# A change to a kernel

A Trainium2 kernel in raw Bass. Each change is traced through the code before it is run; then its result is given, and at the end why.

## The inputs

From the reference program:

~~~python
D_MODEL = 1024
BATCH = 1
SEQ = 256
DEPTH = 2
N_A_LAYERS = DEPTH // 2
N_B_LAYERS = DEPTH - N_A_LAYERS
PLE_DIM = 256
DN_ALPHA = (2.0 * DEPTH) ** 0.25
DN_BETA = (8.0 * DEPTH) ** -0.25
NORM_EPS = 1e-5
ML_HEADS = 8
ML_QK_DIM = D_MODEL // (2 * ML_HEADS)
ML_V_DIM = D_MODEL // ML_HEADS
ML_CHUNK = 64
ML_Q_END = ML_HEADS * ML_QK_DIM
ML_K_END = 2 * ML_HEADS * ML_QK_DIM
ML_V_END = ML_K_END + ML_HEADS * ML_V_DIM
ML_I_END = ML_V_END + ML_HEADS
ML_F_END = ML_I_END + ML_HEADS
ML_IN_COLS = ML_F_END + D_MODEL
MLA_HEADS = 8
MLA_NOPE_DIM = 128
MLA_ROPE_DIM = 64
MLA_V_DIM = 128
MLA_KV_RANK = 256
MLA_Q_RANK = 384
ROPE_THETA = 10000.0
ATTN_BLOCK = 128
PEER_HEADS = 8
PEER_N_KEYS = 128
PEER_N_EXPERTS = PEER_N_KEYS * PEER_N_KEYS
PEER_KEY_DIM = 256
PEER_HALF = PEER_KEY_DIM // 2
PEER_TOPK = 16
PEER_BLOCK = 128
DEPTH_2 = 1
RET_HEADS = 4
RET_QK_DIM = 128
RET_V_DIM = 256
RET_CHUNK = 128
RET_QK_W = RET_HEADS * RET_QK_DIM
RET_V_W = RET_HEADS * RET_V_DIM
def setup_inputs(seed=0):
    out = dict(first_inputs(seed))
    for name, value in second_inputs(seed + 1).items():
        if name != "x":
            out[name + "_2"] = value
    return out
def setup_inputs(seed=0):
    import zlib
    import numpy as np
    out = dict(_drawn_inputs(seed))
    spreads = {}
    factors = {'kv_norm_g': 4.924, 'b_q_norm_g': 6.532, 'na_rel_bias_2': 8.0, 'ffn2_post_norm_2': 3.654}
    for name, (base, spread) in spreads.items():
        noise = np.random.default_rng([zlib.crc32(name.encode()), seed]).standard_normal(out[name].shape)
        drawn = base * np.exp(spread * noise) if base else spread * noise
        out[name] = __import__('jax').numpy.asarray(drawn.astype(out[name].dtype))
    for name, factor in factors.items():
        out[name] = (out[name] * factor).astype(out[name].dtype)
    return out
~~~

## The kernel

This version passes the check below. Parts that the changes do not touch are left out, as marked.

~~~python
from contextlib import ExitStack
import numpy as np
import concourse.bass as bass
from concourse import mybir
P = 128
D = 1024
T = 256
TB = T // P
KC = D // P
RING = 4
BODY = 8
F32 = mybir.dt.float32
# ... lines 13 to 21 left out
DN_ALPHA = (2.0 * LAYERS) ** 0.25
# ... lines 23 to 32 left out
GATE_ROWS = [slice(0, H8), slice(32, 32 + H8)]
GATE_WIDTH = 32 + H8
KV_RANK, ROPE, Q_RANK = 256, 64, 384
LATENTS = KV_RANK + ROPE + Q_RANK
MLA_SCALE = (128 + 64) ** -0.5
TOPK = 16
# ... lines 39 to 47 stand in the diff
NA_SCALE = 64 ** -0.5
FF_TILES = 2816 // P
PEER_TILES = [("wq", 16), ("keys", 2), ("u", EXPERT_TILES), ("ple_proj", 2), ("v", EXPERT_TILES), ("ple_gate", 8)]
# ... lines 51 to 68 left out
    out, at = {}, 0
# ... lines 70 to 85 left out
        out += [((name, "out", h - 1), 1)] if h else []
        out += [((name, "probs", h), 1)]
    return out + [((name, "out", H8 - 1), 1)]
# ... lines 89 to 102 stand in the diff
    [("gates", 1), ("a_qk", 8), ("gate_cols", 1)]
    + attention_order("ml", ["decay", "scores"], ["out"])
    + turn("ml_out") + turn("ln0_0") + peer_slots(0) + turn("ln0_1") + turn("x1")
# ... lines 106 to 113 left out
SPLIT_STAGES = {"a_qk", "a_v", "a_og", "a_out", "b_out", "wq0", "u0", "v0", "ple_gate0", "kv_q_down", "wq1", "u1", "v1", "ple_gate1", "ffn1_in", "ffn1_out",
# ... lines 115 to 117 left out
TILE_NAMES = [name for name, n in STREAM for _ in range(n)]
TURNED_STAGES = ("a_out", "wq0", "ple_gate0", "kv_q_down", "wq1", "ple_gate1", "ffn1_in", "rqk", "ret_out", "mix_out",
                 "ffn2_in")
# ... lines 121 to 127 stand in the diff
        for j in range(n if name in SPLIT_STAGES else 0):
            k = int(low_on_pool(name, j))
            done[k] += 1
# ... lines 131 to 133 left out
SLOT = starts(SLOT_ORDER)
SECOND = starts([(name, n - (FIRST_GROUP if name in ("u0", "u1") else 0)) for name, n in STREAM
                 if name in ("wq0", "u0", "wq1", "u1", "ffn1_in", "nqk", "ffn2_in")])
# ... lines 137 to 140 left out
def program(nc, a, out):
    with ExitStack() as ctx:
        def sbuf(name, shape, dt=F32):
            return ctx.enter_context(nc.sbuf_tensor(name, shape, dt))
        def sem(name):
            return ctx.enter_context(nc.semaphore(name))
# ... lines 147 to 149 left out
        big = sbuf("big", [P, EXPERT_TILES * T])
        X = sbuf("X", [P, TB, D])
# ... lines 152 to 155 left out
        SC = sbuf("SC", [P, 4096])
        tops = sbuf("tops", [P, 1024])
        ident = sbuf("ident", [P, P])
        iota = sbuf("iota", [P, P])
# ... lines 160 to 166 left out
        def shaped(v, *shape):
            if len(shape) == 1:
                return v
            names = "abcd"[:len(shape)]
            return v.rearrange(f"p ({' '.join(names)}) -> p {' '.join(names)}",
                               **{k: s for k, s in zip(names, shape)})
        def buf(at, *shape):
            return shaped(big[:, at:at + int(np.prod(shape))], *shape)
        BK = 2048
        acc = ps[:, 0:4, :]
        def acc_rows(tb):
            return ps[:, 2 * tb:2 * tb + 2, :].rearrange("p a b -> p (a b)")
# ... lines 179 to 193 stand in the diff
        latent_diag = shaped(tops[:, 0:512], TB, 2, P)
        TV = shaped(tops[:, 0:512], TB, 2 * H8, TOPK)
        TI = shaped(tops[:, 512:1024].bitcast(U32), TB, 2 * H8, TOPK)
        TIf = shaped(ps[:, 1, :], TB, 2 * H8, TOPK)
        firsts = shaped(ps[:, 2, :], TB, 2 * H8, TOPK)
        FI = shaped(SC[:, 2048:2304].bitcast(U32), TB, H8, TOPK)
        halves = [SC[:, 2304 + k * T:2304 + (k + 1) * T].bitcast(U32) for k in range(2)]
        HL = shaped(ps[:, 0, :], 2, TB, H8, TOPK)
        FV = shaped(SC[:, 3328:3584], TB, H8, TOPK)
        route_index = [shaped(tops[:, k * T:(k + 1) * T], TB, H8, TOPK) for k in range(2)]
# ... lines 204 to 219 left out
        staged = sem("staged")
        x_hi_ready = sem("x_hi_ready")
        xt_split = sem("xt_split")
        mla_out_hi = sem("mla_out_hi")
        na_out_hi = sem("na_out_hi")
        routes_here = sem("routes_here")
        routes_turned = sem("routes_turned")
        tile_landed = [sem(f"tile_landed{i}") for i in range(RING)]
        tiles_begun = sem("tiles_begun")
        slot_full = [sem(f"slot_full{i}") for i in range(4)]
        slot_moved = [sem(f"slot_moved{i}") for i in range(4)]
        acc_full = sem("acc_full")
        acc_moved = sem("acc_moved")
# ... lines 233 to 266 left out
        probs_ready = sem("probs_ready")
        logits_ready = sem("logits_ready")
# ... lines 269 to 278 stand in the diff
        inner_step = sem("inner_step")
        decay_wanted = sem("decay_wanted")
        stored = sem("stored")
        def tile_here(pe, i, turns=0):
# ... lines 283 to 289 left out
        def part_free(eng, i, turns=0):
# ... lines 291 to 295 left out
        def used(name):
            return slice(0, LATENTS if name == "kv_q_down" else D)
        def take_high(act, name, j, turns=0):
# ... lines 299 to 302 left out
        def low_here(eng, n, turns=0):
            on, count = LOW[n]
            eng.wait_ge(tiles_low[on], turns * BODY + count)
        def take_low(eng, name, j, turns=0):
# ... lines 307 to 309 left out
            eng.tensor_tensor(part(w_lo, i)[:, at], tile(i)[:, at], part(w_hi, i)[:, at], ALU.subtract
                              ).then_inc(tiles_low[LOW[n][0]], 1)
        def slot_free(pe, s, turns=0):
            if s >= 4:
                pe.wait_ge(slot_moved[s % 4], turns + s // 4)
        def slot_here(eng, s, turns=0):
            eng.wait_ge(slot_full[s % 4], turns + s // 4 + 1)
        def moved(eng, s, n=1):
            for k in range(max(s, s + n - 4), s + n):
                eng.wait_ge(slot_moved[k % 4], k // 4 + 1)
        def full(ins, s):
            return ins.then_inc(slot_full[s % 4], 1)
        def free(ins, s):
            return ins.then_inc(slot_moved[s % 4], 1)
# ... lines 324 to 330 left out
        def head_rows(h):
            return slice(64 * (h % 2), 64 * (h % 2) + 64)
        class Steps:
            def __init__(self, eng, s):
                self.eng, self.sem, self.n = eng, s, 0
            def __call__(self, ins):
                ins.then_inc(self.sem, 1)
                self.n += 1
            def wait(self):
                self.eng.wait_ge(self.sem, self.n)
# ... lines 341 to 414 left out
        CONSTS = [(ident[:], "ident"), (iota[:], "iota"), (ml_sel[0:H8], "ml_sel"), (ml_mask, "ml_mask"),
# ... lines 416 to 419 left out
        def _(sp):
# ... lines 421 to 429 left out
            def stream(name, w):
                n, j = w.shape[0], 0
                if n >= 3 * BODY:
                    for j in range(BODY):
                        load(name, w, j)
                    looped = LOOPED_U if name in ("u0", "u1") else n - n % BODY
                    with sp.Fori(1, looped // BODY, 1) as turns:
# ... lines 437 to 446 left out
            for tb in range(TB):
                for f in range(2):
                    at = slice(512 * f, 512 * f + 512)
# ... lines 450 to 453 left out
        def _(pool):
# ... lines 455 to 459 left out
            def load_rows(k, wait=None):
                if k:
                    pool.wait_ge(rows_used, k)
                if wait:
                    pool.wait_ge(*wait)
# ... lines 465 to 471 stand in the diff
                for j in range(BODY):
                    take_low(pool, name, j)
                with pool.Fori(1, LOOPED_U // BODY, 1) as turns:
                    for j in range(BODY):
                        take_low(pool, name, j, turns)
# ... lines 477 to 494 stand in the diff
                for f in range(2):
                    at = slice(512 * f, 512 * f + 512)
# ... lines 497 to 499 left out
            def sum_first(name, total, addend):
                n = SUM_TURNS.index(name)
                pool.wait_ge(products_here, 3 * n + 1)
                for f in range(2):
                    at = slice(512 * f, 512 * f + 512)
# ... lines 505 to 508 left out
            for layer in range(LAYERS):
# ... lines 510 to 512 left out
                load_rows(2 * layer + 1, (tiles_gated, tiles_with_gates(layer, EXPERT_TILES - 1)))
# ... lines 514 to 525 left out
            for dst, name in ((ret_cos, "ret_cos"), (ret_sin, "ret_sin"), (na_colmask, "na_colmask"),
                              (ret_logit, "ret_logit"), (ret_up, "ret_up"), (ret_down, "ret_down")):
                src = a[name] if name != "ret_logit" else a[name].to_broadcast([P, 2 * RET_H])
# ... lines 529 to 538 left out
        def _(pe):
# ... lines 540 to 564 left out
            def first_tall(name, s, turn):
# ... lines 566 to 575 left out
                for k in range(KC):
                    if k % 2 == 0:
                        moved(pe, SLOT[f"turn_{turn}"] + k // 2)
# ... lines 579 to 637 left out
            def split_to_acc(name, width=D, per_tile=1, turn=None):
                for k in range(0, KC, per_tile):
                    if turn and k % 2 == 0:
                        moved(pe, SLOT[f"turn_{turn}"] + k // 2)
# ... lines 642 to 660 left out
            def turn_normed(name):
                n, first = LN_TURNS.index(name), SLOT[f"turn_{name}"]
                pe.wait_ge(rows_in, 16 * sum(ROW_SETS[:n + 1]))
                for q in range(4):
                    slot_free(pe, first + q)
                    for c in range(2):
                        nc.tensor.matmul(bank(first + q)[:, c * T:(c + 1) * T].rearrange("p (a b) -> p a b", a=TB),
                                         rows[:, 1, (2 * q + c) * P:(2 * q + c + 1) * P],
                                         ident[:, None, :].to_broadcast([P, TB, P]), start=(c == 0), stop=False)
# ... lines 670 to 722 left out
            def tokens(src):
# ... lines 724 to 727 left out
            s = SLOT["gates"]
# ... lines 729 to 761 left out
            moved(pe, SLOT["a_qk"], 8)
            ml_first(0)
            for h in range(H8):
# ... lines 765 to 767 left out
                moved(pe, SLOT[("ml", "scores", h)])
# ... lines 769 to 780 left out
            def peer(layer):
# ... lines 782 to 785 left out
                for half in range(2):
                    moved(pe, SLOT[f"wq{layer}"], 8 * half + 8)
# ... lines 788 to 798 left out
                                    begins_tile(mm)
                            full(mm, s)
# ... lines 801 to 807 stand in the diff
                for k, src in enumerate((route_index[0], FV, route_index[1])):
                    for tb in range(TB):
                        at = T * (k // 2) + tb * P
                        mm = nc.tensor.transpose(routes[:, k % 2, at:at + P], src[:, tb].rearrange("p h k -> p (h k)"),
                                                 ident[:])
                mm.then_inc(routes_here, 1)
# ... lines 814 to 829 stand in the diff
                for n in range(4):
                    s = SLOT[f"ple_proj{layer}"] + n
                    slot_free(pe, s)
                    tb, at = n // 2, 512 * (n % 2)
                    for c in range(2):
                        mm = nc.tensor.matmul(bank(s), pT[:, c, tb * P:(tb + 1) * P],
# ... lines 836 to 840 left out
                def down(j, turns=0):
                    pe.wait_ge(staged, turns * BODY + (EXPERT_TILES * layer + j + 1))
                    split_wide(f"v{layer}", j, (x_hi, x_lo), j % BODY, j == 0, j == EXPERT_TILES - 1, turns)
                for j in range(BODY):
                    down(j)
                with pe.Fori(1, EXPERT_TILES // BODY - 1, 1) as turns:
                    for j in range(BODY, 2 * BODY):
                        down(j, turns - 1)
                for j in range(EXPERT_TILES - BODY, EXPERT_TILES):
# ... lines 850 to 886 left out
            to_acc("uq_rope", lambda k, tb: latT[:, 2 + k, tb * P:(tb + 1) * P], 3, width=512,
                   here=lambda k: moved(pe, SLOT["latents"] + 1 + k // 2))
            moved(pe, SLOT["latents"])
# ... lines 890 to 919 left out
            moved(pe, SLOT["up_k"], 4)
            moved(pe, SLOT["rope"], 3)
            moved(pe, SLOT["uq_nope"])
# ... lines 923 to 925 left out
            moved(pe, SLOT["uq_nope"], 4)
            def b_out_of(h, blocks=None):
                moved(pe, SLOT[("mla", "out", h)])
                split_wide("b_out", h, (x_hi, x_lo), h, h == 0, h == H8 - 1, blocks=blocks)
            for h in range(H8):
# ... lines 931 to 941 left out
                moved(pe, s)
# ... lines 943 to 953 left out
            def ffn(n, turn):
# ... lines 955 to 958 left out
                with pe.Fori(1, 2 * FF_TILES // BODY, 1) as turns:
# ... lines 960 to 983 left out
            def na_out(h):
                moved(pe, SLOT[("na", "probs", h)])
# ... lines 986 to 991 left out
            moved(pe, SLOT["nqk"], 8)
# ... lines 993 to 1046 left out
        def _(act):
            step = Steps(act, act_step)
            sqrts = [0]
            S = nc.scalar
# ... lines 1051 to 1058 left out
            def rms_root(src, at):
# ... lines 1060 to 1062 left out
                S.activation(col[:, 1, at:at + 1], col[:, 2, at:at + 1], ACT.Sqrt, scale=1.0 / D, bias=eps[:, 0:1]
                             ).then_inc(sqrt_done, 1)
            def roots_by_block(name):
                n = LN_TURNS.index(name)
                act.wait_ge(mean_ready, n + 1)
                for f in range(2):
                    at = slice(512 * f, 512 * f + 512)
                    S.activation(X[:, 0, at], X[:, 0, at], ACT.Identity, bias=col[:, 2, 0:1]).then_inc(first_centred, 1)
                    square_roots(1, f)
            def turned(name, dst, gain=None):
                for q in range(2):
                    s = SLOT[f"turn_{name}"] + q
                    slot_here(act, s)
                    if gain is None:
                        free(S.copy(dst[:, 2 * q:2 * q + 2, :].rearrange("p a b -> p (a b)"), bank(s)), s)
                    else:
                        for c in range(2):
                            k = 2 * q + c
                            ins = S.mul(dst[:, k, :], bank(s)[:, c * T:(c + 1) * T], cols[:, gain + k:gain + k + 1])
                            if c == 0:
                                step(ins)
                        free(ins, s)
            def turned_parts(name, gain=None):
                for q in range(4):
                    s = SLOT[f"turn_{name}"] + q
                    slot_here(act, s)
                    if gain is None:
                        ins = S.copy(x_hi[:, 2 * q:2 * q + 2, :].rearrange("p a b -> p (a b)"), bank(s))
                    else:
                        for c in range(2):
                            k = 2 * q + c
                            ins = S.mul(x_hi[:, k, :], bank(s)[:, c * T:(c + 1) * T], cols[:, gain + k:gain + k + 1])
                    ins.then_inc(x_hi_ready, 1)
# ... lines 1096 to 1100 left out
            def split_from_slots(name, dst, n, first=1, following=None):
                for j in range(first, n + 2):
# ... lines 1103 to 1106 left out
                    if j >= 2:
                        s = SLOT[name] + j - 2
                        slot_here(act, s)
                        free(S.copy(dst[:, j - 2, :], bank(s)[:, 0:T]), s)
            def take_second(name, n, s, turns=0):
                slot_here(act, s, turns * 2)
# ... lines 1113 to 1121 left out
            def pairs_from_slots(name, dst):
                for q in range(4):
                    s = SLOT[name] + q
                    slot_here(act, s)
# ... lines 1126 to 1136 left out
            def log_sigmoid_part(dst, src, tmp):
                step(S.activation(tmp, src, ACT.Abs))
                step.wait()
                step(S.activation(tmp, tmp, ACT.Exp, scale=-1.0))
                step.wait()
                return S.activation(dst, tmp, ACT.Ln, bias=1.0)
# ... lines 1143 to 1151 left out
            S.activation(ml_rows[0:H8, 9, :], ml_rows[0:H8, 8, :], ACT.Exp, scale=-1.0).then_inc(floor_ready, 1)
# ... lines 1153 to 1157 left out
            def ml_decay(h):
                s = SLOT[("ml", "decay", h)]
                slot_here(act, s)
                if h >= 2:
                    moved(act, SLOT[("ml", "scores", h - 2)])
                step(S.activation(ml_w[:, h % 2, 0:T], bank(s)[:, 0:T], ACT.Exp, scale=-1.0,
                                  bias=gate_cols[:, 0, h:h + 1]))
                step.wait()
                ins = S.activation(ml_w[:, h % 2, T:T + P], bank(s)[:, T:T + P], ACT.Exp, scale=-1.0,
                                   bias=gate_cols[:, 1, h:h + 1])
                free(ins, s)
            ml_decay(0)
            for h in range(H8):
# ... lines 1171 to 1176 left out
                slot_here(act, s)
# ... lines 1178 to 1185 left out
            def peer(layer):
# ... lines 1187 to 1189 left out
                for half in range(2):
                    for tb in range(TB):
                        for g in range(2):
                            s = SLOT[f"scores{layer}"] + 4 * half + 2 * tb + g
                            slot_here(act, s)
                            at = tb * 2048 + (8 * half + 4 * g) * P
                            free(S.copy(SC[:, at:at + 512], bank(s)), s)
                def experts(j, turns=0):
                    s = u_slot(layer, j)
                    slot_here(act, s, turns * 2)
                    free(S.activation(expert_rows(j, turns), bank(s)[:, 0:T], ACT.Gelu), s)
                def second_of(j):
                    if j >= FIRST_GROUP + 4:
                        act.wait_ge(gelus_done, gelus_before(j - 3))
                    take_second(f"u{layer}", j - FIRST_GROUP, u_slot(layer, j))
                def gelus_before(j):
                    return (EXPERT_TILES - FIRST_GROUP) * layer + j - FIRST_GROUP
                def experts_with_gates(j):
                    done, total = gated_before(j), seconds[:, (SECOND[f"u{layer}"] + j - FIRST_GROUP) % 4]
                    moved(act, u_slot(layer, j))
                    if done < T:
                        ins = S.activation(expert_rows(j, 0)[:, done:T], total[:, done:T], ACT.Gelu)
                        if not done:
                            ins.then_inc(gelus_done, 1)
# ... lines 1214 to 1217 left out
                        S.activation(gelu_of(j)[:, 0:done], total[:, 0:done], ACT.Gelu).then_inc(gelus_done, 1)
                        act.wait_ge(gelus_done, gelus_before(j + 1))
                        act.sem_inc(gelu_ready, 1)
# ... lines 1221 to 1262 stand in the diff
                    experts_with_gates(j)
                def stage(j, turns=0):
                    act.wait_ge(tiles_begun, turns * BODY + (TILE[f"v{layer}"] + j - BODY + 2))
                    S.copy(x_hi[:, j % BODY, :], expert_rows(j, turns)).then_inc(staged_hi, 1)
                act.wait_ge(tiles_gated, tiles_with_gates(layer, EXPERT_TILES - 2))
                stage(0)
                stage(1)
                with act.Fori(0, EXPERT_TILES // BODY - 1, 1) as turns:
# ... lines 1271 to 1273 left out
                act.wait_ge(tiles_gated, tiles_with_gates(layer, EXPERT_TILES - 1))
                for j in range(EXPERT_TILES - BODY + 1, EXPERT_TILES):
                    take_high(act, f"v{layer}", j)
                    if j + 1 < EXPERT_TILES:
                        stage(j + 1)
                    n = j - (EXPERT_TILES - BODY + 2)
                    if 0 <= n < 4:
                        s = SLOT[f"ple_proj{layer}"] + n
                        slot_here(act, s)
# ... lines 1283 to 1306 left out
            for tb in range(TB):
                act.wait_ge(latents_here, tb + 1)
                for k, (lo, hi) in enumerate(((0, KV_RANK), (KV_RANK + ROPE, LATENTS))):
                    step.wait()
                    step(S.activation(sq_junk[:, 0:hi - lo], latent[:, tb, lo:hi], ACT.Square, scale=(hi - lo) ** -0.5,
                                      accum_out=col[:, 2, 2 * tb + k:2 * tb + k + 1]))
                step.wait()
                S.activation(col[:, 1, 2 * tb:2 * tb + 2], col[:, 2, 2 * tb:2 * tb + 2], ACT.Sqrt, bias=eps[:, 1:2]
                             ).then_inc(sqrt_done, 1)
            for q, parts in ((1, ((2, GAIN_Q), (3, GAIN_Q + 1))), (2, ((4, GAIN_Q + 2),)),
                             (0, ((0, GAIN_KV), (1, GAIN_KV + 1)))):
                s = SLOT["latents"] + q
                slot_here(act, s)
                for c, (k, gain) in enumerate(parts):
                    ins = S.mul(latT[:, k, :], bank(s)[:, c * T:(c + 1) * T], cols[:, gain:gain + 1])
                    if c + 1 < len(parts):
                        step(ins)
                free(ins, s)
            for tb in range(TB):
                acc_here(act, "uq_rope", tb)
                ins = S.copy(q_rope[:, tb].rearrange("p a h c -> p h a c"),
                             acc_rows(tb)[:, 0:512].rearrange("p (h a c) -> p h a c", h=H8, a=2))
                ins.then_inc(acc_moved, 1)
            pairs_from_slots("up_k", k_nope)
            for q in range(2):
                s = SLOT["rope"] + q
                slot_here(act, s)
                free(S.copy(q_ropeT[:, 2 * q:2 * q + 2, :].rearrange("p a b -> p (a b)"), bank(s)), s)
            s = SLOT["rope"] + 2
            slot_here(act, s)
# ... lines 1337 to 1339 left out
            def exponents(name, n, h, dst, parts, scale):
                act.wait_ge(maxima_ready, n + h + 1)
                for tb, (lo, hi) in enumerate(parts):
                    src = bank(SLOT[(name, "scores", h)]) if name == "mla" else na_s[:, h % 2]
                    step(S.activation(dst[:, h % 2, lo:hi], src[:, lo:hi], ACT.Exp, scale=scale,
                                      bias=col[:, 2 + h % 2, 8 + tb:9 + tb],
# ... lines 1346 to 1348 left out
            def probs_over(name, h, dst, width):
                s = SLOT[(name, "probs", h)]
                slot_here(act, s)
# ... lines 1352 to 1355 left out
            for h in range(H8):
# ... lines 1357 to 1362 left out
                slot_here(act, s)
# ... lines 1364 to 1367 left out
            def ffn(n):
# ... lines 1369 to 1382 left out
                with act.Fori(1, looped, 1) as turns:
# ... lines 1384 to 1418 left out
            def na_out(h):
                s = SLOT[("na", "out", h)]
                slot_here(act, s)
# ... lines 1422 to 1475 left out
        def _(dve):
# ... lines 1477 to 1479 left out
            def tt(out, x, y, op):
                step(V.tensor_tensor(out, x, y, op))
# ... lines 1482 to 1486 left out
            def wait():
                step.wait()
# ... lines 1489 to 1502 left out
            def turned(name, dst, gain=None):
                for q in range(2, 4):
# ... lines 1505 to 1508 left out
                    else:
                        for c in range(2):
                            k = 2 * q + c
                            ins = V.tensor_scalar(dst[:, k, :], bank(s)[:, c * T:(c + 1) * T],
# ... lines 1513 to 1518 left out
            def low_parts(name, first, last, gain=None):
                for q in range(first, last):
                    s = SLOT[f"turn_{name}"] + q
                    dve.wait_ge(x_hi_ready, 4 * PART_TURNS.index(name) + q + 2)
                    if gain is None:
                        c = slice(2 * q, 2 * q + 2)
                        ins = V.tensor_tensor(x_lo[:, c, :], bank(s).rearrange("p (a b) -> p a b", a=2),
                                              x_hi[:, c, :], ALU.subtract)
                    else:
                        for c in range(2):
                            k = 2 * q + c
                            ins = V.scalar_tensor_tensor(out=x_lo[:, k, :], in0=bank(s)[:, c * T:(c + 1) * T],
# ... lines 1531 to 1549 left out
            def rows_here():
                counts["rows"] += 1
                dve.wait_ge(rows_in, 16 * sum(ROW_SETS[:counts["rows"]]))
# ... lines 1553 to 1562 left out
            def layer_norm(name, turn):
                for tb, total in enumerate((X[:, 0, :], acc_rows(1))):
                    acc_here(dve, name, tb)
                    ins = V.scalar_tensor_tensor(out=total, in0=X[:, tb, :], scalar=DN_ALPHA, in1=acc_rows(tb),
                                                 op0=ALU.mult, op1=ALU.add)
                    if tb == 0:
                        ins.then_inc(acc_moved, 1)
# ... lines 1570 to 1585 left out
                for f in range(2):
                    at = slice(512 * f, 512 * f + 512)
                    V.scalar_tensor_tensor(out=X[:, 1, at], in0=total[:, at], scalar=mv[:, 1, 0:1],
                                           in1=rows[:, 0, at], op0=ALU.subtract, op1=ALU.mult).then_inc(turn_ready, 1)
# ... lines 1590 to 1621 left out
            def post_norm(name, weight, halves=False):
                for tb in range(TB):
# ... lines 1624 to 1626 left out
                    for f in range(2 if halves else 1):
                        at = slice(512 * f, 512 * f + 512) if halves else slice(0, D)
# ... lines 1629 to 1638 left out
            V.tensor_tensor(x_lo[:], XT, x_hi[:], ALU.subtract).then_inc(xt_split, 1)
            lows("a_qk", 0, 2)
            s = SLOT["gates"]
            slot_here(dve, s)
# ... lines 1643 to 1654 left out
            tt(R(4), R(4), R(2), ALU.subtract)
# ... lines 1656 to 1659 left out
            tt(R(6), R(0), R(5), ALU.subtract)
# ... lines 1661 to 1664 left out
            tt(R(8), R(5), R(7), ALU.add)
# ... lines 1666 to 1670 left out
            slot_here(dve, s)
# ... lines 1672 to 1675 left out
            def weighted_scores(h):
                s = SLOT[("ml", "scores", h)]
                slot_here(dve, s)
                moved(dve, SLOT[("ml", "decay", h)])
                if h >= 2:
                    slot_here(dve, SLOT[("ml", "out", h - 2)])
                free(V.scalar_tensor_tensor(out=ml_p[:, h % 2, :], in0=bank(s)[:, 0:384], scalar=ML_SCALE,
                                            in1=ml_w[:, h % 2, :], op0=ALU.mult, op1=ALU.mult), s)
            def head_stats(h):
                moved(dve, SLOT[("ml", "out", h)])
# ... lines 1686 to 1691 left out
                for tb in range(TB):
                    ts(ml_hn[:, tb, h * P:(h + 1) * P], ml_raw[:, tb, h, 0:P], mv[:, H8 * tb + h, 0:1], None,
                       ALU.subtract)
# ... lines 1695 to 1703 left out
            tt(c16(3), c16(2), gate_cols[:, 2:4, :], ALU.max)
# ... lines 1705 to 1707 left out
            tt(col[:, 3, :], col[:, 2, :], col[:, 2, :], ALU.mult)
            wait()
            tt(col[:, 4, :], col[:, 3, :], mv[:, :, 1], ALU.mult)
# ... lines 1711 to 1713 left out
            tt(col[:, 5, :], col[:, 1, :], col[:, 2, :], ALU.mult)
# ... lines 1715 to 1739 left out
            def routing(layer):
                for tb in range(TB):
                    top16([SC[:, tb * 2048 + j * P:tb * 2048 + (j + 1) * P] for j in range(16)],
# ... lines 1743 to 1748 left out
                c = shaped(SC[:, 0:2048], H8, TOPK, TOPK)
                for tb in range(TB):
                    tt(c, v(firsts, tb)[:, :, 0, :, None].to_broadcast([P, H8, TOPK, TOPK]),
                       v(TV, tb)[:, :, 1, None, :].to_broadcast([P, H8, TOPK, TOPK]), ALU.add)
# ... lines 1753 to 1763 left out
                tt(fv, fv, top[:, :, None].to_broadcast([P, 16, TOPK]), ALU.subtract)
# ... lines 1765 to 1768 left out
                for tb in range(TB):
                    for k in range(2):
                        lists = TIf[:, tb].rearrange("p (h c) k -> p h c k", c=2)
                        tt(c, HL[:, k, tb, :, :, None].to_broadcast([P, H8, TOPK, TOPK]),
                           iota[:, None, None, 0:TOPK].to_broadcast([P, H8, TOPK, TOPK]), ALU.is_equal)
                        wait()
                        tt(c, c, lists[:, :, k, None, :].to_broadcast([P, H8, TOPK, TOPK]), ALU.mult)
# ... lines 1776 to 1779 left out
            def gates_from_exps(layer):
# ... lines 1781 to 1786 left out
                tt(fv, fv, col[:, 3, 0:16, None].to_broadcast([P, 16, TOPK]), ALU.mult)
                wait()
                dve.sem_inc(routes_ready, 1)
            def peer(layer):
                turned_parts(f"ln{layer}_0")
                lows_and_sums(f"wq{layer}", 1, 16, peer_q, lambda tb: scaled_rows(f"ln{layer}_0", tb))
                moved(dve, SLOT[f"scores{layer}"], 8)
                routing(layer)
# ... lines 1795 to 1814 stand in the diff
                def sum_of(j):
                    add_second(f"u{layer}", j - FIRST_GROUP, u_slot(layer, j),
                               seconds[:, (SECOND[f"u{layer}"] + j - FIRST_GROUP) % 4])
                def gate_tile(j):
                    done, k = gated_before(j), tiles_with_gates(layer, j)
                    dve.wait_ge(gelu_ready, k)
# ... lines 1821 to 1835 stand in the diff
                for j in range(EXPERT_TILES - 2, EXPERT_TILES):
                    sum_of(j)
                    gate_tile(j)
                def stage(j, turns=0):
                    dve.wait_ge(staged_hi, turns * BODY + (EXPERT_TILES * layer + j + 1))
                    V.tensor_tensor(x_lo[:, j % BODY, :], expert_rows(j, turns), x_hi[:, j % BODY, :],
                                    ALU.subtract).then_inc(staged, 1)
                stage(0)
                stage(1)
                with dve.Fori(0, EXPERT_TILES // BODY - 1, 1) as turns:
# ... lines 1846 to 1848 left out
                for j in range(EXPERT_TILES - BODY + 1, EXPERT_TILES):
                    take_low(dve, f"v{layer}", j)
                    if j + 1 < EXPERT_TILES:
# ... lines 1852 to 1857 left out
                else:
                    for tb in range(TB):
                        dve.wait_ge(sigmoids_here, TB + tb + 1)
                        tt(ple_sig[:, tb, :], acc_rows(tb), ple_side[:, tb, :], ALU.mult)
# ... lines 1862 to 1867 left out
            tt(X[:, 1, :], X[:, 1, :], ple_sig[:, 1, :], ALU.add)
# ... lines 1869 to 1880 left out
            ts(turns_[:], turns_[:], ROUND, None, ALU.subtract)
# ... lines 1882 to 1896 left out
            def rotate(o1, o2, x1, x2, cos, sin, tmp, pause=lambda n: None):
                wait()
                tt(o1, x1, cos, ALU.mult)
                tt(tmp, x2, sin, ALU.mult)
                tt(o2, x1, sin, ALU.mult)
                pause(0)
                wait()
                tt(o1, o1, tmp, ALU.subtract)
                pause(1)
                wait()
                tt(tmp, x2, cos, ALU.mult)
                pause(2)
                wait()
                tt(o2, o2, tmp, ALU.add)
# ... lines 1911 to 1915 left out
            def latent_roots(tb):
                counts["sqrt"] += 1
                dve.wait_ge(sqrt_done, counts["sqrt"])
                at = slice(2 * tb, 2 * tb + 2)
# ... lines 1920 to 1937 left out
            for tb in range(TB):
                bc = lambda v: v[:, None, :].to_broadcast([P, H8, 32])
# ... lines 1940 to 1944 left out
            def maxima(h, src, parts, scale):
# ... lines 1946 to 1948 left out
                ts(col[:, 2 + h % 2, 8:10], col[:, 2 + h % 2, 10:12], -scale, None, ALU.mult)
# ... lines 1950 to 1959 left out
            def mla_max(h):
                s = SLOT[("mla", "scores", h)]
                slot_here(dve, s)
                if h >= 2:
                    slot_here(dve, SLOT[("mla", "probs", h - 2)])
# ... lines 1965 to 1972 left out
            for h in range(H8):
# ... lines 1974 to 1981 left out
                free(V.tensor_tensor(x_lo[:, h, :], bank(s)[:, 0:T], x_hi[:, h, :], ALU.subtract), s)
            layer_norm("b_out", "ln1_0")
            peer(1)
            def ffn(n):
                base, looped = SLOT[f"ffn{n}"], 2 * FF_TILES // BODY
                def product(j, turns=0):
                    at = slice(j, j + 1) if isinstance(turns, int) else ds(turns * 4 + j, 1)
# ... lines 1989 to 1997 left out
                    V.tensor_tensor(act_lo[:, at, :], inner, act_hi[:, at, :], ALU.subtract).then_inc(inner_step, 1)
# ... lines 1999 to 2137 left out
def constants():
# ... lines 2139 to 2145 left out
    cc = np.arange(64)[None, :]
    sel = np.zeros((H8, H8, P), f)
    sel[np.arange(H8), np.arange(H8)] = 1.0
    return {
        "ident": np.eye(P, dtype=f),
        "iota": np.tile(np.arange(P, dtype=f), (P, 1)),
# ... lines 2152 to 2163 left out
    for g, at in enumerate(GATE_ROWS):
        gate_w[:, at] = w[:, 2048 + g * H8:2048 + (g + 1) * H8]
    kv_up, uq = i["kv_w_up"].reshape(KV_RANK, H8, 2 * P), i["b_w_uq"][0].reshape(Q_RANK, H8, P + ROPE)
    at = np.clip(np.arange(64)[None, :] - np.arange(64)[:, None] + 15, 0, 30)
# ... lines 2168 to 2220 left out
~~~

## The check

Each version is built for the chip and then run in the instruction-level simulator with its race detector on. The run must end, and the outputs must be finite and agree with the reference within bounds. A version can fail by a data race, a semaphore race, a deadlock, NaN or inf, wrong values, a read of memory that it has not written, or a refusal by the build. The simulator fills memory that was never written with NaN and refuses most reads of bytes that still belong to an earlier tile. The race detector takes semaphore waits and drains, with what follows from them, as order. Queue order serves between TensorE's matmuls and transposes, except in the row-tile case below; on another engine it does not order a compute instruction's write after an earlier compute instruction's read, whatever the distance. It also counts as data races, when nothing orders them, two engines on one PSUM bank and 32-partition quadrant, reads included; two matmuls from different row tiles of one tiling mode into one bank and quadrant; and two Pool instructions in which different Q7 cores both read or both write the same 16 partitions, the cores being counted from each operand's start partition. A wait on an engine's compute instruction covers its earlier compute instructions. Most reads of SBUF or PSUM bytes last written under another tensor's name are refused, padding included.

## Change 1, to the kernel above

~~~diff
--- before.py
+++ after.py
@@ -39,9 +39,10 @@
 EXPERT_TILES = 128
 GROUP = 4
 GROUPS = T // GROUP
-LOOPED_U = 48
-FIRST_GROUP = 52
-EXPS_AT = 40
+PIECES = 3
+LOOPED_U = 40
+ROUTES_AT = 42
+FIRST_GROUP = 45
 RET_H = 4
 FILLERS = {"latents": 8, "ml_out": 24, "ln0_0": 8, "ln0_1": 8, "ln1_0": 8, "ln1_1": 8, "rms1": 24, "rms2": 26, "rms3": 26}
 RET_SCALE = 128 ** -0.5
@@ -89,14 +90,19 @@
 def peer_slots(layer):
     return [(f"wq{layer}", 16), (f"scores{layer}", 8), (f"u{layer}", EXPERT_TILES + GROUPS),
             (f"ple_proj{layer}", 4)]
+def after(n):
+    return FIRST_GROUP + (5 * n) // 4
+GROUP_AT = {after(n): n for n in range(GROUPS)}
+def groups_before(j):
+    return sum(after(n) < j for n in range(GROUPS))
 def u_slot(layer, j):
-    return SLOT[f"u{layer}"] + j + min(max(j - FIRST_GROUP, 0), GROUPS)
+    return SLOT[f"u{layer}"] + j + groups_before(j)
 def group_slot(layer, n):
-    return u_slot(layer, FIRST_GROUP + n) + 1
+    return u_slot(layer, after(n)) + 1
 def tiles_with_gates(layer, j):
     return (EXPERT_TILES - FIRST_GROUP - 1) * layer + j - FIRST_GROUP
 def gated_before(j):
-    return GROUP * min(max(j - FIRST_GROUP, 0), GROUPS)
+    return GROUP * groups_before(j)
 def turn(name):
     return [(f"turn_{name}", 4)]
 SLOT_ORDER = (
@@ -121,7 +127,7 @@
 def low_on_pool(name, j):
     if name in TURNED_STAGES:
         return j == 0
-    return name in ("u0", "u1") and (j < FIRST_GROUP or (j < FIRST_GROUP + GROUPS and j % 2 == 1))
+    return name in ("u0", "u1") and (j < FIRST_GROUP or (j <= after(GROUPS - 1) and j % 2 == 1))
 def low_counts():
     out, done = [], [0, 0]
     for name, n in STREAM:
@@ -179,15 +185,18 @@
         def bank(s):
             return ps[:, 4 + s % 4, :]
         rows = SC[:, 2 * 1024:4 * 1024].rearrange("p (r n) -> p r n", r=2)
-        gated_rows = shaped(SC[:, 0:1024], 2, GROUP, P)
-        place = shaped(SC[:, 1024:2048], 2, GROUP, P)
-        distance = shaped(SC[:, 2048:3072], 2, GROUP, P)
+        gated_rows = shaped(SC[:, 0:1536].bitcast(BF16), 2, PIECES, GROUP, P)
+        chosen_rows = shaped(SC[:, 1536:2048].bitcast(BF16), 2, GROUP, P)
+        place = shaped(SC[:, 2048:2560].bitcast(BF16), 2, GROUP, P)
+        gate_low = SC[:, 2560:2560 + T]
+        gate_rest = SC[:, 3584:3584 + T]
+        rounded = SC[:, 3840:4096].bitcast(BF16).rearrange("p (k t) -> p k t", k=2)
         gelus = shaped(SC[:, 3072:3584], 2, T)
         routes = ps[:, 0:2, :]
-        slots = SC[:, 3584:3584 + T]
+        slots = SC[:, 2816:2816 + T]
         def gelu_of(j):
             return ps[:, 2 + j % 2, 0:T] if gated_before(j) < T else gelus[:, j % 2]
-        pT = shaped(SC[:, 0:512], 2, T)
+        pT = shaped(SC[:, 3584:4096], 2, T)
         expert_tokens = big[:, :].rearrange("p (e t) -> p t e", t=T)
         seconds = shaped(tops[:, 0:1024], 4, T)
         diag = shaped(tops[:, 0:T], TB, P)
@@ -269,10 +278,10 @@
         routes_ready = sem("routes_ready")
         softmax_wanted = sem("softmax_wanted")
         softmax_exps = sem("softmax_exps")
+        rows_chosen = sem("rows_chosen")
         gate_rows = sem("gate_rows")
+        gate_low_rows = sem("gate_low_rows")
         place_rows = sem("place_rows")
-        distances = sem("distances")
-        distances_abs = sem("distances_abs")
         gelu_ready = sem("gelu_ready")
         gates_kept = sem("gates_kept")
         tiles_gated = sem("tiles_gated")
@@ -465,7 +474,7 @@
                 for r in range(ROW_SETS[k]):
                     pool.dma_start(rows[:, r, :], a[f"rows{k}"][r:r + 1, :].to_broadcast([P, D])).then_inc(rows_in, 16)
             def load_p(layer):
-                moved(pool, group_slot(layer, GROUPS - 1))
+                pool.wait_ge(gate_rows, 2 * (GROUPS * layer + 1))
                 pool.dma_start(pT, a[f"p{layer}"]).then_inc(p_in, 16)
             def experts(layer):
                 name = f"u{layer}"
@@ -477,18 +486,18 @@
                 for j in range(LOOPED_U, EXPERT_TILES):
                     if low_on_pool(name, j):
                         take_low(pool, name, j)
-                    if j == FIRST_GROUP + GROUPS:
+                    if j == EXPERT_TILES - 8:
                         load_p(layer)
-                    n = j - FIRST_GROUP + 2
-                    if n == 0:
-                        pool.wait_ge(routes_turned, layer + 1)
-                    if 0 <= n < GROUPS:
+                    if j + 1 in GROUP_AT:
+                        n = GROUP_AT[j + 1]
+                        if n == 0:
+                            pool.wait_ge(routes_turned, layer + 1)
                         if n >= 2:
-                            pool.wait_ge(place_rows, GROUPS * layer + n - 1)
+                            slot_here(pool, group_slot(layer, n - 2))
                         of = slots[:, GROUP * n:GROUP * n + GROUP]
-                        nc.gpsimd.tensor_tensor(distance[:, n % 2], iota[:, None, :].to_broadcast([P, GROUP, P]),
-                                                of[:, :, None].to_broadcast([P, GROUP, P]), ALU.subtract
-                                                ).then_inc(distances, 1)
+                        nc.gpsimd.tensor_tensor(place[:, n % 2], iota[:, None, :].to_broadcast([P, GROUP, P]),
+                                                of[:, :, None].to_broadcast([P, GROUP, P]), ALU.is_equal
+                                                ).then_inc(place_rows, 1)
             def scale_first(name):
                 n = LN_TURNS.index(name)
                 pool.wait_ge(rows_in, 16 * sum(ROW_SETS[:n + 1]))
@@ -801,7 +810,7 @@
                 with pe.Fori(0, LOOPED_U // BODY, 1) as turns:
                     for j in range(BODY):
                         split_tall(f"u{layer}", j, u_slot(layer, j), turns)
-                for j in range(LOOPED_U, LOOPED_U + 2):
+                for j in range(LOOPED_U, ROUTES_AT):
                     split_tall(f"u{layer}", j, u_slot(layer, j))
                 pe.wait_ge(routes_ready, layer + 1)
                 acc_free(pe, f"v{layer}", TB - 1)
@@ -814,16 +823,19 @@
                 def gate_group(n):
                     s = group_slot(layer, n)
                     slot_free(pe, s)
-                    pe.wait_ge(gate_rows, GROUPS * layer + n + 1)
+                    pe.wait_ge(gate_rows, 2 * (GROUPS * layer + n + 1))
                     pe.wait_ge(place_rows, GROUPS * layer + n + 1)
+                    pe.wait_ge(gate_low_rows, GROUPS * layer + n + 1)
                     for t in range(GROUP):
-                        mm = nc.tensor.matmul(bank(s)[:, t * P:(t + 1) * P], place[:, n % 2, t],
-                                              gated_rows[:, n % 2, t], start=True, stop=True)
+                        for piece in range(PIECES):
+                            mm = nc.tensor.matmul(bank(s)[:, t * P:(t + 1) * P], place[:, n % 2, t],
+                                                  gated_rows[:, n % 2, piece, t],
+                                                  start=(piece == 0), stop=(piece == PIECES - 1))
                     full(mm, s)
-                for j in range(LOOPED_U + 2, EXPERT_TILES):
+                for j in range(ROUTES_AT, EXPERT_TILES):
                     (split_twin if j >= FIRST_GROUP else split_tall)(f"u{layer}", j, u_slot(layer, j))
-                    if 0 <= j - FIRST_GROUP < GROUPS:
-                        gate_group(j - FIRST_GROUP)
+                    if j in GROUP_AT:
+                        gate_group(GROUP_AT[j])
                 pe.wait_ge(p_in, 16 * (layer + 1))
                 for c in range(2):
                     tile_here(pe, TILE[f"ple_proj{layer}"] + c)
@@ -1221,42 +1233,38 @@
                 def keep_gates(n):
                     s = group_slot(layer, n)
                     slot_here(act, s)
-                    tiles = slice(FIRST_GROUP + n + 1, EXPERT_TILES)
+                    tiles = slice(after(n) + 1, EXPERT_TILES)
                     S.copy(expert_tokens[:, GROUP * n:GROUP * n + GROUP, tiles].rearrange("p t e -> p e t"),
                            bank(s).rearrange("p (t e) -> p e t", t=GROUP)[:, tiles, :]).then_inc(gates_kept, 1)
-                def distances_of(n):
-                    act.wait_ge(distances, GROUPS * layer + n + 1)
-                    S.activation(distance[:, n % 2], distance[:, n % 2], ACT.Abs).then_inc(distances_abs, 1)
-                def places(n):
-                    act.wait_ge(distances_abs, GROUPS * layer + n + 1)
+                def low_rows(n):
+                    act.wait_ge(rows_chosen, GROUPS * layer + n + 1)
                     if n >= 2:
                         slot_here(act, group_slot(layer, n - 2))
-                    S.activation(place[:, n % 2], distance[:, n % 2], ACT.Relu, scale=-1.0, bias=1.0
-                                 ).then_inc(place_rows, 1)
+                    for t in range(GROUP):
+                        at = GROUP * n + t
+                        ins = S.mul(gated_rows[:, n % 2, 2, t], chosen_rows[:, n % 2, t], gate_low[:, at:at + 1])
+                    ins.then_inc(gate_low_rows, 1)
                 for j in range(2, BODY):
                     take_high(act, f"u{layer}", j)
                     experts(j - 2)
-                with act.Fori(1, EXPS_AT // BODY, 1) as turns:
+                with act.Fori(1, LOOPED_U // BODY, 1) as turns:
                     for j in range(BODY):
                         take_high(act, f"u{layer}", j, turns)
                         experts(j - 2, turns)
                 act.wait_ge(softmax_wanted, layer + 1)
                 S.activation(FV[:], FV[:], ACT.Exp).then_inc(softmax_exps, 1)
-                for j in range(EXPS_AT, EXPERT_TILES):
+                for j in range(LOOPED_U, EXPERT_TILES):
                     take_high(act, f"u{layer}", j)
                     if j - 2 < FIRST_GROUP:
                         experts(j - 2)
                     else:
                         second_of(j - 2)
-                    n = j - FIRST_GROUP
-                    if 0 <= n < GROUPS:
-                        places(n)
+                    if j in GROUP_AT:
+                        low_rows(GROUP_AT[j])
                     if j - 2 >= FIRST_GROUP:
                         experts_with_gates(j - 2)
-                    if 0 <= n - 2 < GROUPS:
-                        keep_gates(n - 2)
-                    if 0 <= n + 1 < GROUPS:
-                        distances_of(n + 1)
+                    if j - 2 in GROUP_AT:
+                        keep_gates(GROUP_AT[j - 2])
                 take_high(act, f"v{layer}", 0)
                 for j in range(EXPERT_TILES - 2, EXPERT_TILES):
                     second_of(j)
@@ -1795,20 +1803,33 @@
                 gates_from_exps(layer)
                 dve.wait_ge(routes_here, layer + 1)
                 V.tensor_copy(slots, routes[:, 0, T:2 * T]).then_inc(routes_turned, 1)
+                gates = routes[:, 1, 0:T]
+                step(V.tensor_copy(rounded[:, 0], gates))
+                wait()
+                tt(gate_rest, gates, rounded[:, 0], ALU.subtract)
+                wait()
+                step(V.tensor_copy(rounded[:, 1], gate_rest))
+                wait()
+                tt(gate_low, gate_rest, rounded[:, 1], ALU.subtract)
+                step(V.tensor_copy(routes[:, 1, :], rounded.rearrange("p k t -> p (k t)")))
+                wait()
                 def rows_of(n):
                     if n >= 2:
                         slot_here(dve, group_slot(layer, n - 2))
                     tokens = slice(GROUP * n, GROUP * n + GROUP)
-                    over = lambda v: v[:, :, None].to_broadcast([P, GROUP, P])
-                    tt(gated_rows[:, n % 2], iota[:, None, :].to_broadcast([P, GROUP, P]),
-                       over(routes[:, 0, tokens]), ALU.is_equal)
-                    wait()
-                    V.tensor_tensor(gated_rows[:, n % 2], gated_rows[:, n % 2], over(routes[:, 1, tokens]), ALU.mult
-                                    ).then_inc(gate_rows, 1)
+                    V.tensor_tensor(chosen_rows[:, n % 2], iota[:, None, :].to_broadcast([P, GROUP, P]),
+                                    routes[:, 0, tokens, None].to_broadcast([P, GROUP, P]), ALU.is_equal
+                                    ).then_inc(rows_chosen, 1)
+                    dve.wait_ge(rows_chosen, GROUPS * layer + n + 1)
+                    for piece in range(2):
+                        part_of = routes[:, 1, piece * T + tokens.start:piece * T + tokens.stop]
+                        V.tensor_tensor(gated_rows[:, n % 2, piece], chosen_rows[:, n % 2],
+                                        part_of[:, :, None].to_broadcast([P, GROUP, P]), ALU.mult
+                                        ).then_inc(gate_rows, 1)
                 def apply_gates(n):
                     s = group_slot(layer, n)
                     dve.wait_ge(gates_kept, GROUPS * layer + n + 1)
-                    tiles = slice(0, FIRST_GROUP + n + 1)
+                    tiles = slice(0, after(n) + 1)
                     h = expert_tokens[:, GROUP * n:GROUP * n + GROUP, tiles].rearrange("p t e -> p e t")
                     free(V.tensor_tensor(h, h, bank(s).rearrange("p (t e) -> p e t", t=GROUP)[:, tiles, :], ALU.mult),
                          s)
@@ -1821,15 +1842,14 @@
                     h = expert_rows(j, 0)[:, 0:done]
                     V.tensor_tensor(h, gelu_of(j)[:, 0:done], h, ALU.mult).then_inc(tiles_gated, 1)
                 for j in range(FIRST_GROUP, EXPERT_TILES):
-                    n = j - FIRST_GROUP
-                    if n < GROUPS:
-                        rows_of(n)
-                    if n >= 2:
+                    if j in GROUP_AT:
+                        rows_of(GROUP_AT[j])
+                    if j - 2 >= FIRST_GROUP:
                         sum_of(j - 2)
                     if not low_on_pool(f"u{layer}", j):
                         take_low(dve, f"u{layer}", j)
-                    if 0 <= n - 2 < GROUPS:
-                        apply_gates(n - 2)
+                    if j - 2 in GROUP_AT:
+                        apply_gates(GROUP_AT[j - 2])
                     if gated_before(j - 2):
                         gate_tile(j - 2)
                 take_low(dve, f"v{layer}", 0)
~~~

### Trace

1. Hunks in order.
 - Constants: `LOOPED_U` 48→40, `FIRST_GROUP` 52→45, `EXPS_AT` gone, `ROUTES_AT` 42 and `PIECES` 3 new.
 - `after(n)`, `GROUP_AT` and `groups_before` spread the 64 groups; `u_slot`, `group_slot`, `gated_before` and `low_on_pool` follow.
 - SC map: bf16 `gated_rows`, `chosen_rows`, `place`; new `gate_low`, `gate_rest`, `rounded`; `slots` and `pT` move.
 - Semaphores: `rows_chosen` and `gate_low_rows` in, `distances` and `distances_abs` out.
 - Pool: `load_p` waits on `gate_rows` and runs at tile 120; Pool now writes `place` itself by `is_equal`.
 - PE: routes at tile 42, three matmuls per token.
 - ACT: `low_rows` replaces `places` and `distances_of`.
 - DVE: gates split in PSUM bank 1, `rows_of` rewritten, loop keyed on `GROUP_AT`.

2. Group indices. `after(0)`=45, `after(1)`=46, `after(2)`=47, `after(3)`=48, `after(4)`=50, `after(63)`=45+78=123. All are distinct, so `GROUP_AT` has 64 keys. `u_slot(45)` is base+45, group 0 is base+46, `u_slot(46)` is base+47. Tile 49 has four groups before it, giving base+53; group 3 is base+52. Tile 127 gives base+191, the last of 192 slots. `gated_before(124)`=256. The arithmetic is dense and unique.

3. SC sizes in fp32 words. `gated_rows` needs 2·3·4·128=3072 bf16, which is 1536 words: 0–1536. `chosen_rows` takes 1536–2048, `place` 2048–2560, `gate_low` 2560–2816, `slots` 2816–3072, `gelus` 3072–3584, `gate_rest` 3584–3840, `rounded` 3840–4096 (512 bf16). These are disjoint. `pT` is 512 words at 3584–4096, over `gate_rest` and `rounded`. Also `rows = SC[:, 2 * 1024:4 * 1024]` as two rows: `rows[:, 0]` is 2048–3072 and `rows[:, 1]` is 3072–4096. The new `pT` therefore lies inside `rows[:, 1]`, columns 512–1024; the old one, 0–512, lay outside `rows`.

4. The DVE split. The FV transposes (k=1) land at `routes[:, 1, 0:256]`, so `gates` is right. Every dependent operation has `wait()` between it and its producer, and the copy over `routes[:, 1, :]` follows reads already waited for. The PSUM output is the fp32 `ps` view, so the narrow-write rule of the Trainium skill's PSUM page is not met. `gate_low` is not waited for on the spot by itself, but the last `wait()` counts its step too. Is 16 bits plus a remainder exact enough? hi + mid + bf16 of the rest keeps about 24 bits, so values hold.

5. `rows_of` and `low_rows`, n=0: `rows_chosen` reaches 1, DVE waits for it, writes pieces 0 and 1, `gate_rows` reaches 2. ACT waits for `rows_chosen`>=1, writes piece 2, `gate_low_rows` reaches 1. PE waits for 2, 1 and 1. For n=2 the buffers of n=0 return: DVE, ACT and Pool each wait on `group_slot(layer, 0)` full, which PE raises after all twelve matmuls, themselves after ACT read `chosen_rows`. For n=63 in layer 0 the values are 64, 128, 64, and layer 1 adds 64, 128, 64. Reuse is ordered.

6. Could the engines wait in a ring? PE after tile 41 waits for `routes_ready`; DVE gets there through `softmax_exps`, raised by ACT after its loop, which consumes slots up to tile 37. Pool supplies lows for tiles below 45 and waits for `routes_turned` only after tile 44's low. Group 0 at tile 45 needs ACT at j=45, which first consumes slot 43, and DVE at j=45, which calls `rows_of` first. Group n at DVE waits only for group n-2, raised after an earlier tile. No ring shows.

7. Operands: Pool's `tensor_tensor` reads SBUF only (`iota`, `slots`) and writes SBUF, which is legal. PE takes both operands in bf16. ACT takes a `[P, 1]` scale from `gate_low`. `BF16` is defined, if at all, on a line left out; nothing printed speaks against it.

8. `load_p`: `pool.wait_ge(gate_rows, 2 * (GROUPS * layer + 1))`, so 2 in layer 0 and 130 in layer 1. That value comes after DVE's waited reads of `rounded` and `gate_rest`. The load at 3584–4096 is safe against what stood there before.

9. Who next writes 3584–4096? Pool's `load_rows(2 * layer + 1, (tiles_gated, tiles_with_gates(layer, EXPERT_TILES - 1)))`, whose DMA writes `rows[:, r, :]` for r in `range(ROW_SETS[k])`. `turn_normed` reads `rows[:, 1, ...]` after `16 * sum(ROW_SETS[:n + 1])`, and `ln0_1` has a turn, so set 1 most likely carries row 1. The literal of `ROW_SETS` is left out.

10. Does anything end PE's reads of `pT` before that DMA? PE reads `pT[:, c, tb * P:(tb + 1) * P]` in the four `ple_proj` matmul pairs, after tile 127 of u. The DMA waits for `rows_used` >= 1 and for `tiles_gated` at tile 127 (82 in layer 0). The last increment comes from DVE's `gate_tile(127)`, which follows ACT's gelu, `sum_of(127)` and PE's u127 slot. That chain ends at PE's u127 matmuls, which come before `ple_proj`. `ple_proj` n=3 itself waits by `slot_free` for u127's slot to be moved, so its reads run beside the gelu and the gating of that tile.

11. Could another link close it? The v0 load needs ring space: u126, u127, two `ple_proj` tiles, then v0 in a ring of 4, so it waits on u126. The omitted `part_free` might wait for a `ple_proj` tile's beginning, but that is raised within the loop and does not cover n=3. v0's matmuls need `staged`, which follows all the gating. The `ple_proj` slots are read by ACT in its v loop, after `act.wait_ge(tiles_gated, tiles_with_gates(layer, EXPERT_TILES - 1))`. So no consumer's progress past `ple_proj` feeds `tiles_gated`. Lines 510–512 on Pool are left out; the printed guard of this load names `tiles_gated` only.

12. Weighing. Indices, the bf16 pieces and the new semaphores close. The riskiest move is `pT` into `rows[:, 1]`: a rows DMA may overwrite it while PE still reads it, and no printed wait orders the two. The detector goes by order, so timing does not save it; with bad timing the values would be wrong as well. The forecast is a data race in layer 0 between the `ple_proj` matmuls and the load of the `ln0_1` rows.

Verdict before the run: it fails with a data race (chance of passing: 17 in 100).

### Result

The version was refused by the build.

~~~text
AssertionError: tensor_tensor on nc.gpsimd: is_equal with in0 dt.float32, in1 dt.float32 and out dt.bfloat16 has no Pool-engine datapath: with a floating-point out the Pool engine runs only pow, or add, subtract and mult on floating-point inputs (neuron-cc: NCC_IBIR766 "the Pool engine only supports pow/add/subtract/mult for float TensorTensor", or NCC_IXCG966 / NCC_IXCG083 when in0 is a 32- or 64-bit integer); use nc.vector.tensor_tensor
  line 2238, in kernel: program(nc, aps, out.rearrange("a (t p) d -> p (a t) d", p=P))
  line 462, in program: @block.gpsimd
  line 521, in _: experts(layer)
  line 498, in experts: nc.gpsimd.tensor_tensor(place[:, n % 2], iota[:, None, :].to_broadcast([P, GROUP, P]),
~~~

## Trying a fix

The message refuses `is_equal` on `nc.gpsimd` with two float32 inputs and a bfloat16 output: with a floating-point output Pool runs only pow, add, subtract and mult here. Change 1 set this off in `experts`, replacing Pool's subtract by a compare that writes `place`. Step 7 passed it on memory space alone. The repair can supply the compare on an engine that has it, with `place_rows` still raised. DVE fits: it wrote `slots`, already waits for group n-2, and makes `chosen_rows` by the same compare. No other printed Pool compare needs mending. The refusal came before any run, so the race of steps 9 to 12 stayed hidden; Pool's rows load must also wait for the last `ple_proj` slot, since its DMA overwrites `pT`.

~~~diff
--- before.py
+++ after.py
@@ -489,14 +489,4 @@
                     if j == EXPERT_TILES - 8:
                         load_p(layer)
-                    if j + 1 in GROUP_AT:
-                        n = GROUP_AT[j + 1]
-                        if n == 0:
-                            pool.wait_ge(routes_turned, layer + 1)
-                        if n >= 2:
-                            slot_here(pool, group_slot(layer, n - 2))
-                        of = slots[:, GROUP * n:GROUP * n + GROUP]
-                        nc.gpsimd.tensor_tensor(place[:, n % 2], iota[:, None, :].to_broadcast([P, GROUP, P]),
-                                                of[:, :, None].to_broadcast([P, GROUP, P]), ALU.is_equal
-                                                ).then_inc(place_rows, 1)
             def scale_first(name):
                 n = LN_TURNS.index(name)
@@ -520,4 +510,5 @@
                 scale_first(f"ln{layer}_0")
                 experts(layer)
+                slot_here(pool, SLOT[f"ple_proj{layer}"] + 3)
                 load_rows(2 * layer + 1, (tiles_gated, tiles_with_gates(layer, EXPERT_TILES - 1)))
                 take_low(pool, f"ple_gate{layer}", 0)
@@ -1818,4 +1809,7 @@
                         slot_here(dve, group_slot(layer, n - 2))
                     tokens = slice(GROUP * n, GROUP * n + GROUP)
+                    V.tensor_tensor(place[:, n % 2], iota[:, None, :].to_broadcast([P, GROUP, P]),
+                                    slots[:, tokens, None].to_broadcast([P, GROUP, P]), ALU.is_equal
+                                    ).then_inc(place_rows, 1)
                     V.tensor_tensor(chosen_rows[:, n % 2], iota[:, None, :].to_broadcast([P, GROUP, P]),
                                     routes[:, 0, tokens, None].to_broadcast([P, GROUP, P]), ALU.is_equal
~~~

DVE has the compare, and its waits after the `slots` copy cover that write; the wait on `group_slot(layer, n - 2)` frees `place`. PE still gets one `place_rows` per group. The added Pool wait follows the last read of `pT`, and PE reaches that slot with `load_p` already issued, so no ring forms. The risk is a further fault in left-out lines, since this version has never run; passing is more likely than not. Chance of passing: 72 in 100.

The patched version passed the check.

The run confirms the cure: the compare on DVE builds and the simulated check passes; nothing was run on a chip. The `ple_proj` wait was not tested alone. That the DMA "overwrites `pT`" rests on the left-out `ROW_SETS`, and the wait on a left-out call of `full`, both likely. Given up are the compare's place on Pool, beside DVE, and a rows load during `ple_proj`. `routes_turned` keeps no printed wait and could go if no left-out line waits on it.

## Why change 1 failed

The operand dtypes follow from the views: `iota` comes from `sbuf(..., dt=F32)` by default, `slots` is an unconverted slice of the F32 `SC`, and `place` is `SC[:, 2048:2560].bitcast(BF16)`. The deciding rule comes from the message: a comparison is outside the operations that Pool can run in a `tensor_tensor` with a floating-point out, whatever memory its operands lie in.

The kernel before the change obeyed the rule at this place. There Pool did only `ALU.subtract`, and ACT finished the one-hot with `ACT.Abs` and `ACT.Relu`.

Nothing reaches a chip, since the build makes no program.

The trace in hindsight. Step 7 went wrong: "Pool's `tensor_tensor` reads SBUF only (`iota`, `slots`) and writes SBUF, which is legal." It checked the memory of the operands and left out the ALU op and the dtypes. The printed diff held the hint: the removed Pool call used `ALU.subtract` and needed two ACT passes to become a one-hot, while every other printed `ALU.is_equal` stood on DVE. Replacing that chain with one Pool comparison was the novelty to question, and the step should have called it unsettled.

Step 12 then forecast a possible race and did not weigh a refusal, which is met first, at build. The arithmetic of steps 2, 3 and 5 recounts correctly. The overlap of `pT` with `rows[:, 1]` (3584 to 4096) is real as printed, but no run showed the race named from it: the patched version keeps the overlap and adds a Pool wait against it.

To carry over. When a change gives a Pool `tensor_tensor` a different ALU op or a different dtype, check op, input dtypes and out dtype together against what Pool can run: per the message, a `tensor_tensor` comparison with a floating-point out is refused. A multi-engine workaround that the change removes may be there for that reason.
